# A change to a kernel

A Trainium2 kernel in Tile for eight cores. Each change is traced through the code before it is run; then its result is given, and at the end why.

## The inputs

From the reference program:

~~~python
D_MODEL = 1024
BATCH = 1
SEQ = 512
DEPTH = 1
HEAD_DIM = 64
DIFF_HEADS = 8
DIFF_VDIM = 2 * HEAD_DIM
NSA_HEADS = 16
NSA_GROUPS = 4
NSA_HPG = NSA_HEADS // NSA_GROUPS
CMP_BLOCK = 32
CMP_STRIDE = 16
CMP_HIDDEN = 256
SEL_BLOCK = 64
SEL_TOP = 16
WINDOW = 512
FORCED_SCORE = 1e4
D_FF = 4 * D_MODEL
ROPE_THETA = 10000.0
EPS = 1e-6
Q_BLOCK = 128
DIFF_QK = DIFF_HEADS * 2 * HEAD_DIM
DIFF_V = DIFF_HEADS * DIFF_VDIM
NSA_Q = NSA_HEADS * HEAD_DIM
NSA_KV = NSA_GROUPS * HEAD_DIM
NSA_GATE = NSA_HEADS * 3
MERGE_GATE = 2 * D_MODEL
COLUMN_SPLITS = (DIFF_QK, DIFF_QK, DIFF_V, NSA_Q, NSA_KV, NSA_KV, NSA_KV, NSA_KV, NSA_KV, NSA_KV, NSA_GATE, MERGE_GATE)
D_IN = DIFF_QK * 2 + DIFF_V + NSA_Q + 6 * NSA_KV + NSA_GATE + MERGE_GATE
kernel_name = "hybrid_diffattn_nsa_gated_block"
~~~

The reference program's inputs, by name, type and shape, before any split over the cores:

~~~text
x: bfloat16 [1, 512, 1024]
ln_mix_g: bfloat16 [1, 1024]
w_in: bfloat16 [1, 1024, 7728]
diff_q_norm_g: bfloat16 [1, 64]
diff_k_norm_g: bfloat16 [1, 64]
diff_lambda_q1: bfloat16 [1, 64]
diff_lambda_k1: bfloat16 [1, 64]
diff_lambda_q2: bfloat16 [1, 64]
diff_lambda_k2: bfloat16 [1, 64]
diff_subln_g: bfloat16 [1, 128]
nsa_q_norm_g: bfloat16 [1, 64]
nsa_k_norm_g: bfloat16 [1, 3, 64]
cmp_pos_k: bfloat16 [1, 32, 64]
cmp_pos_v: bfloat16 [1, 32, 64]
cmp_k_w1: bfloat16 [1, 2048, 256]
cmp_k_w2: bfloat16 [1, 256, 64]
cmp_v_w1: bfloat16 [1, 2048, 256]
cmp_v_w2: bfloat16 [1, 256, 64]
w_proj_diff: bfloat16 [1, 1024, 1024]
w_proj_nsa: bfloat16 [1, 1024, 1024]
w_out: bfloat16 [1, 1024, 1024]
ln_mlp_g: bfloat16 [1, 1024]
w_mlp_up: bfloat16 [1, 1024, 4096]
w_mlp_down: bfloat16 [1, 4096, 1024]
~~~

## The kernel

This version passes the check below.

~~~python
import numpy as np
from concourse import mybir
import concourse.bass as bass
BF = mybir.dt.bfloat16
F16 = mybir.dt.float16
F32 = mybir.dt.float32
ALU = mybir.AluOpType
ACTF = mybir.ActivationFunctionType
AX = mybir.AxisListType
GROUPS = [list(range(8))]
EPS = 1e-6
NEG = -1.0e30
LAMBDA_INIT = 0.2
NT = 4
NBANK = 6
FIN_PE = 3
EVAC_ACT = [[0, 0, 1], [1, 0, 0], [0, 1, 0], [1, 1, 1]]
ORDER = """
g h0 g h1 h0 h1 h0 h2 h0 h1 h0 h2 q00 h3 h1 h2 h1 h2 h3 q00 v00 h2 v10 v00 q00 h3 v10 q00 q10 h3 q00 h3 v20 q10 q00 q10 ci v20 q10 q10 q10 q11 ci ci
v30 q11 q10 q11 v30 q01 q10 q11 q11 q30 q01 q01 q11 q01 q00 q11 q30 q01 hd0 q00 q11 q30 q01 q30 s00 hd0 hd1 s00 hd0 q30 q01 q21 q01 s00 hd1 s00 s00
v11 q21 lam hd1 s00 q30 s01 s00 q30 v11 q21 s00 lam q30 v31 v11 s01 q21 lam gt0 v11 s01 dc0 v31 s01 s01 hd1 dc0 q21 v31 s12 hd0 gt0 dc0 q21 s01 dc0
s12 v31 gt1 s01 gt0 s12 dc0 s12 s11 gt1 v01 s11 s12 s11 md0 v01 s11 v01 s01 v21 md0 v01 s02 s11 q20 s02 v21 gt1 s02 v21 s10 q31 s10 v21 s10 q20 s02
q20 q31 s02 q31 q20 s02 q21 q31 q20 s02 s10 s12 q31 s11 q21 s02 s10 s12 co s11 co s22 q31 q20 q31 s22 q20 q31 co q20 s10 s10 s10 s22 s31 dc1 s22 co
s22 s31 dc1 s20 co s31 s22 dc1 s31 s20 dc1 dc1 s31 s20 s22 s20 s23 s23 s20 s23 md1 s23 s23 s13 md1 s20 s13 s13 s03 s20 s13 s23 s13 s23 s20 s03 s03 s13
dc2 s21 s03 s03 s03 s21 dc2 s03 s21 s03 s13 s21 nc0 s30 s21 s32 s30 s12 nc0 s11 s21 dc2 s30 s21 nc0 s32 s30 s13 s31 nc1 s30 s31 s30 mn0 s32 s30 nc1
s21 mn0 s22 dc2 s32 nc1 s23 s30 dc2 nc2 s33 s32 s32 ot0 dc3 s32 s31 nc2 mn1 ot0 dc3 nc2 s33 md2 mn1 ot0 s32 dc3 md2 dc3 ot0 s33 ot0 s33 dc3 mn2 ot0
s33 s33 mn2 ot1 s33 s33 ot1 ml0 nc3 ot1 md3 ml0 nc3 ot1 md3 ot2 ml0 nc3 ml0 ot1 ot2 ot1 ot2 ml0 mn3 ml0 ml1 mn3 ml0 ot2 ml1 ot3 ot2 ot2 ml1 ot3 ml1
fn0 ot3 ot3 ml2 ot3 ot3 ml1 ml2 ml2 ml3 ml1 ml1 ml2 ml3 ml3 fn1 ml2 ml3 ml2 ml3 ml2 ml3 ml3 fn2 fn3 fn3
"""
def input_shard_spec():
    a = ("core_a", "core_b", "hbm")
    return {
        "w_mlp_up": (None, None, a),
        "w_mlp_down": (None, a, None),
        "w_proj_diff": (None, None, a),
        "w_proj_nsa": (None, None, a),
        "w_out": (None, None, a),
    }
def _tables():
    half = 32
    inv = (10000.0 ** (-np.arange(half, dtype=np.float32) / half)).astype(np.float32)
    pos = np.arange(512, dtype=np.float32)
    ang = pos[:, None] * inv[None, :]
    c, n = np.cos(ang), np.sin(ang)
    cs = np.stack([np.concatenate([c, c], 1), np.concatenate([-n, n], 1)], 1)
    cs = cs.reshape(4, 128, 2, 64).transpose(1, 0, 2, 3).astype(np.float16).copy()
    cen = np.arange(32, dtype=np.float32) * 16 + 15.5
    angc = cen[:, None] * inv[None, :]
    cc = np.concatenate([np.cos(angc), np.sin(angc)], 1).astype(np.float32)
    return cs, cc
def kernel(tc, ins, outs):
    nc = tc.nc
    V, A, P, T = nc.vector, nc.scalar, nc.gpsimd, nc.tensor
    cs_np, cc_np = _tables()
    cs_d = nc.inline_tensor(cs_np, name="ropecs")
    cc_d = nc.inline_tensor(cc_np, name="ropecc")
    from contextlib import ExitStack
    es = ExitStack()
    with es:
        cst = es.enter_context(tc.sbuf_pool(name="cst", bufs=1))
        wk = es.enter_context(tc.sbuf_pool(name="wk", bufs=4))
        psm = es.enter_context(tc.psum_pool(name="psm", bufs=1))
        def bank(name, tag="A", bufs=NBANK):
            return psm.tile([128, 512], F32, name=name, tag=tag, bufs=bufs)
        def bankT():
            return bank("pT")[:].bitcast(F16).rearrange("p (k n) -> p k n", k=8)
        pid = nc.sync.partition_id()
        grp = pid // 2
        A.preload_act_table_set("natural_log_exp_and_others")
        def bc(src, n):
            return src.broadcast_to([128, n])
        x = cst.tile([128, NT, 1024], BF, name="x")
        xd = ins["x"][0].rearrange("(t p) d -> p t d", p=128)
        grow = cst.tile([1, 1024], BF, name="grow")
        G = cst.tile([128, 8, 64], BF, name="G")
        cs = cst.tile([128, NT, 2, 64], F16, name="cs")
        W = ins["w_in"][0].rearrange("(k p) c -> p k c", p=128)
        wA = [cst.tile([128, 8, 256], BF, name=f"wA{i}") for i in range(2)]
        wV = [cst.tile([128, 8, 128], BF, name="wV0"), cst.tile([128, 8, 134], BF, name="wV1")]
        wC = cst.tile([128, 8, 128], BF, name="wC")
        wG = [cst.tile([128, 8, 128], BF, name=f"wG{i}") for i in range(2)]
        D = nc.sync.dma_start
        Q = nc.gpsimd.dma_start
        D(out=x[:, 0, :], in_=xd[:, 0, :])
        D(out=grow[:], in_=ins["ln_mix_g"][0:1, :])
        D(out=x[:, 1, :], in_=xd[:, 1, :])
        D(out=G[:, 0, :], in_=bc(ins["diff_q_norm_g"][0:1, :], 64))
        D(out=G[:, 2, :], in_=bc(ins["diff_k_norm_g"][0:1, :], 64))
        D(out=wA[0][:, :, 0:128], in_=W[:, :, bass.ds(pid * 128, 128)])
        D(out=G[:, 4, :], in_=bc(ins["nsa_q_norm_g"][0:1, :], 64))
        D(out=G[:, 6:8, :], in_=ins["nsa_k_norm_g"][0:1, 1:3, :].broadcast_to([128, 2, 64]))
        D(out=cs[:], in_=cs_d[:])
        D(out=x[:, 2, :], in_=xd[:, 2, :])
        D(out=wA[0][:, :, 128:256], in_=W[:, :, bass.ds(pid * 128 + 1024, 128)])
        D(out=x[:, 3, :], in_=xd[:, 3, :])
        D(out=wV[0][:], in_=W[:, :, bass.ds(pid * 128 + 2048, 128)])
        D(out=wC[:, :, 0:64], in_=W[:, :, bass.ds(grp * 64 + 4096, 64)])
        D(out=wC[:, :, 64:128], in_=W[:, :, bass.ds(grp * 64 + 4352, 64)])
        D(out=wA[1][:, :, 0:128], in_=W[:, :, bass.ds(pid * 128 + 3072, 128)])
        D(out=wA[1][:, :, 128:192], in_=W[:, :, bass.ds(grp * 64 + 4608, 64)])
        D(out=wA[1][:, :, 192:256], in_=W[:, :, bass.ds(grp * 64 + 5120, 64)])
        w1 = [cst.tile([128, 16, 256], BF, name=f"w1{i}") for i in range(2)]
        w2 = [cst.tile([128, 2, 64], BF, name=f"w2{i}") for i in range(2)]
        KX = [cst.tile([128, 16, 33], BF, name=f"KX{i}") for i in range(2)]
        pos = cst.tile([16, 2, 128], BF, name="pos")
        for i, sfx in enumerate("kv"):
            D(out=pos[:, i, :], in_=ins[f"cmp_pos_{sfx}"][0].rearrange("(j a) d -> j (a d)", a=2))
        for i, sfx in enumerate("kv"):
            D(out=w1[i][:], in_=ins[f"cmp_{sfx}_w1"][0].rearrange("(j p) h -> p j h", p=128))
        for i, sfx in enumerate("kv"):
            D(out=w2[i][:], in_=ins[f"cmp_{sfx}_w2"][0].rearrange("(m p) d -> p m d", p=128))
        D(out=wV[1][:, :, 0:64], in_=W[:, :, bass.ds(grp * 64 + 4864, 64)])
        D(out=wV[1][:, :, 64:128], in_=W[:, :, bass.ds(grp * 64 + 5376, 64)])
        D(out=wV[1][:, :, 128:134], in_=W[:, :, bass.ds(pid * 6 + 5632, 6)])
        gc = cst.tile([32, 64], BF, name="gc")
        D(out=gc[:], in_=ins["nsa_k_norm_g"][0, 0:1, :].broadcast_to([32, 64]))
        cc = cst.tile([32, 64], F32, name="cc")
        D(out=cc[:], in_=cc_d[:])
        lv = cst.tile([128, 4, 64], BF, name="lv")
        for i, n in enumerate(["diff_lambda_q1", "diff_lambda_k1", "diff_lambda_q2", "diff_lambda_k2"]):
            D(out=lv[:, i, :], in_=bc(ins[n][0:1, :], 64))
        slg = cst.tile([128, 1], BF, name="slg")
        D(out=slg[:], in_=ins["diff_subln_g"].rearrange("o d -> d o"))
        wpd = cst.tile([128, 8, 128], BF, name="wpd")
        wpn = cst.tile([128, 8, 128], BF, name="wpn")
        wo = cst.tile([128, 8, 128], BF, name="wo")
        wup = cst.tile([128, 8, 512], BF, name="wup")
        wdn = cst.tile([128, 4, 1024], BF, name="wdn")
        D(out=wG[0][:], in_=W[:, :, bass.ds(pid * 128 + 5680, 128)])
        D(out=wG[1][:], in_=W[:, :, bass.ds(pid * 128 + 6704, 128)])
        D(out=wpd[:], in_=ins["w_proj_diff"][0].rearrange("(k p) c -> p k c", p=128))
        D(out=wpn[:], in_=ins["w_proj_nsa"][0].rearrange("(k p) c -> p k c", p=128))
        xo = cst.tile([128, NT, 128], BF, name="xo")
        D(out=xo[:], in_=xd[:, :, bass.ds(pid * 128, 128)])
        D(out=wo[:], in_=ins["w_out"][0].rearrange("(k p) c -> p k c", p=128))
        mlgb = cst.tile([128, 128], BF, name="mlgb")
        D(out=mlgb[:], in_=ins["ln_mlp_g"][:, bass.ds(pid * 128, 128)].broadcast_to([128, 128]))
        D(out=wup[:], in_=ins["w_mlp_up"][0].rearrange("(k p) c -> p k c", p=128))
        D(out=wdn[:], in_=ins["w_mlp_down"][0].rearrange("(k p) c -> p k c", p=128))
        ident = cst.tile([128, 128], F16, name="ident")
        P.memset(ident[:], 1.0)
        P.affine_select(out=ident[:], in_=ident[:], pattern=[[-1, 128]], compare_op=ALU.is_equal, fill=0.0, base=0, channel_multiplier=1)
        ones1 = cst.tile([1, 128], BF, name="ones1")
        V.memset(ones1[:], 1.0)
        epsb = cst.tile([128, 1], F32, name="epsb")
        V.memset(epsb[:], EPS)
        b40 = cst.tile([128, 1], F32, name="b40")
        V.memset(b40[:], 40.0)
        mdiag = cst.tile([128, 128], BF, name="mdiag")
        P.memset(mdiag[:], 0.0)
        P.affine_select(out=mdiag[:], in_=mdiag[:], pattern=[[-1, 128]], compare_op=ALU.is_ge, fill=NEG, base=0, channel_multiplier=1)
        mcmp = cst.tile([128, NT, 31], BF, name="mcmp")
        P.memset(mcmp[:], 0.0)
        P.affine_select(out=mcmp[:], in_=mcmp[:], pattern=[[128, NT], [-16, 31]], compare_op=ALU.is_ge, fill=NEG, base=-31, channel_multiplier=1)
        for i in range(2):
            P.memset(KX[i][:, :, 31:33], 0.0)
        def rsqrt(out, ss, scale, parts=128):
            A.activation(out, ss, ACTF.Ln, scale=scale, bias=epsb[0:parts, :])
            A.activation(out, out, ACTF.Exp, scale=-0.5)
        gbc = cst.tile([128, 1024], BF, name="gbc")
        def gains():
            pg = [bank("mm"), bank("mm")]
            for h in range(2):
                T.matmul(pg[h][:], ones1[:], grow[:, h * 512:(h + 1) * 512], start=True, stop=True)
            yield
            for h in range(2):
                V.tensor_copy(gbc[:, h * 512:(h + 1) * 512], pg[h][:])
            yield
        for a in (0, 4):
            P.tensor_scalar(G[:, a, :], G[:, a, :], 0.125, None, ALU.mult)
        for a, b in ((1, 0), (3, 2), (5, 4)):
            P.tensor_copy(G[:, a, :], G[:, b, :])
        Gs = cst.tile([128, 8, 64], BF, name="Gs")
        P.tensor_copy(Gs[:, :, 0:32], G[:, :, 32:64])
        P.tensor_copy(Gs[:, :, 32:64], G[:, :, 0:32])
        Ct = [cst.tile([128, 512], F16, name=f"Ct{t}") for t in range(NT)]
        St = [cst.tile([128, 512], F16, name=f"St{t}") for t in range(NT)]
        def tables(t):
            e = P
            for o, g, i in ((Ct[t], G, 0), (St[t], Gs, 1)):
                e.tensor_tensor(o[:].rearrange("p (g d) -> p g d", d=64), g[:],
                                cs[:, t, i, :].unsqueeze(1).broadcast_to([128, 8, 64]), ALU.mult)
        hTs = [cst.tile([128, 4, 512], F16, name=f"hT{i}") for i in range(2)]
        def hT(k, tok=slice(0, 512)):
            return hTs[k // 4][:, k % 4, tok]
        def ht_tile(t):
            sq = wk.tile([128, 1024], BF, name="sqx", bufs=1)
            ss = wk.tile([128, 1], F32, name="ssx")
            A.activation(sq[:], x[:, t, :], ACTF.Square, accum_out=ss[:])
            rs = wk.tile([128, 1], F32, name="rsx")
            rsqrt(rs[:], ss[:], 1.0 / 1024)
            yield
            xn = wk.tile([128, 1024], F16, name="xn", bufs=2)
            V.tensor_scalar(xn[:], x[:, t, :], rs[:], None, ALU.mult)
            xg = wk.tile([128, 1024], F16, name="xg", bufs=2)
            V.tensor_tensor(xg[:], xn[:], gbc[:], ALU.mult)
            yield
            pt = [bankT(), bankT()]
            for k in range(8):
                T.transpose(pt[k // 4][:, k % 4, :], xg[:, k * 128:(k + 1) * 128], ident[:])
            yield
            V.tensor_copy(hTs[0][:, :, t * 128:(t + 1) * 128], pt[0][:, 0:4, :])
            yield
            A.copy(hTs[1][:, :, t * 128:(t + 1) * 128], pt[1][:, 0:4, :])
            yield
        qT = [cst.tile([128, 2, 512], F16, name="qT0"), cst.tile([128, 3, 512], F16, name="qT1")]
        v16 = [cst.tile([128, NT, 128], BF, name=f"v{i}") for i in range(2)]
        gates = cst.tile([128, NT, 6], F32, name="gates")
        def qk(t, h):
            tok = slice(t * 128, (t + 1) * 128)
            hs = slice(h * 256, (h + 1) * 256)
            pa = bank("mm")[:, 0:256]
            for k in range(8):
                T.matmul(pa, hT(k, tok), wA[h][:, k, :], start=k == 0, stop=k == 7)
            yield
            sq = wk.tile([128, 256], F32, name="sqq", bufs=3)
            A.activation(sq[:], pa, ACTF.Square)
            yield
            ss = wk.tile([128, 4], F32, name="ssq", bufs=4)
            V.tensor_reduce(ss[:], sq[:].rearrange("p (g d) -> p g d", d=64), axis=AX.X, op=ALU.add)
            yield
            rq = wk.tile([128, 4], F32, name="rq", bufs=4)
            rsqrt(rq[:], ss[:], 1.0 / 64)
            yield
            qn = wk.tile([128, 256], F16, name="qn", bufs=3)
            V.tensor_tensor(qn[:].rearrange("p (g d) -> p g d", d=64), pa.rearrange("p (g d) -> p g d", d=64),
                            rq[:].unsqueeze(2).broadcast_to([128, 4, 64]), ALU.mult)
            t1 = wk.tile([128, 256], F16, name="t1", bufs=3)
            t2 = wk.tile([128, 256], F16, name="t2", bufs=3)
            q4 = qn[:].rearrange("p (g h d) -> p g h d", h=2, d=32)
            s4 = St[t][:, hs].rearrange("p (g h d) -> p g h d", h=2, d=32)
            o4 = t2[:].rearrange("p (g h d) -> p g h d", h=2, d=32)
            P.tensor_tensor(o4[:, :, 1, :], q4[:, :, 0, :], s4[:, :, 1, :], ALU.mult)
            V.tensor_tensor(o4[:, :, 0, :], q4[:, :, 1, :], s4[:, :, 0, :], ALU.mult)
            V.tensor_tensor(t1[:], qn[:], Ct[t][:, hs], ALU.mult)
            yield
            rot = wk.tile([128, 256], F16, name="rot", bufs=4)
            V.tensor_tensor(rot[:], t1[:], t2[:], ALU.add)
            yield
            pt = bankT()
            T.transpose(pt[:, 0, :], rot[:, 0:128], ident[:])
            if h == 0:
                T.transpose(pt[:, 1, :], rot[:, 128:256], ident[:])
            else:
                for i in range(2):
                    src = rot[:, 128 + i * 64:192 + i * 64]
                    T.transpose(pt[0:64, 1 + i, :], src, ident[:])
                    T.transpose(pt[64:128, 1 + i, :], src, ident[:])
            yield
            A.copy(qT[h][:, :, tok], pt[:, 0:2 + h, :])
            yield
        def vproj(t, h):
            tok = slice(t * 128, (t + 1) * 128)
            n = 128 + 6 * h
            pb = bank("mm")
            for k in range(8):
                T.matmul(pb[:, 0:n], hT(k, tok), wV[h][:, k, :], start=k == 0, stop=k == 7)
            yield
            A.copy(v16[h][:, t, :], pb[:, 0:128])
            yield
            if h:
                th = wk.tile([128, 6], F32, name="thg")
                V.tensor_scalar(th[:], pb[:, 128:134], -40.0, None, ALU.max)
                yield
                A.activation(th[:], th[:], ACTF.Exp, scale=-1.0)
                A.activation(th[:], th[:], ACTF.Ln, bias=1.0)
                A.activation(gates[:, t, :], th[:], ACTF.Exp, scale=-1.0)
                yield
        nlam = cst.tile([128, 1], F32, name="nlam")
        slg8 = cst.tile([128, 1], F32, name="slg8")
        def lam():
            ljunk = cst.tile([128, 64], F32, name="ljunk")
            ls = cst.tile([128, 2], F32, name="ls")
            V.tensor_tensor_reduce(ljunk[:], lv[:, 0, :], lv[:, 1, :], 1.0, 0.0, ALU.mult, ALU.add, ls[:, 0:1])
            V.tensor_tensor_reduce(ljunk[:], lv[:, 2, :], lv[:, 3, :], 1.0, 0.0, ALU.mult, ALU.add, ls[:, 1:2])
            yield
            le = cst.tile([128, 2], F32, name="le")
            A.activation(le[:], ls[:], ACTF.Exp)
            yield
            V.scalar_tensor_tensor(nlam[:], le[:, 1:2], -LAMBDA_INIT, le[:, 0:1], ALU.add, ALU.subtract)
            V.tensor_scalar(slg8[:], slg[:], 1.0 - LAMBDA_INIT, None, ALU.mult)
            yield
        hid = [cst.tile([128, 2, 32], BF, name=f"hid{i}") for i in range(2)]
        vcm = cst.tile([64, 64], BF, name="vcm")
        kcT = cst.tile([128, 32], F16, name="kcT")
        kr = cst.tile([32, 128], F16, name="kr")
        def cmp_in():
            pkv = bank("mm")
            for k in range(8):
                T.matmul(pkv[:], wC[:, k, :], hT(k), start=k == 0, stop=k == 7)
            pp = bank("mm")
            for i in range(2):
                T.matmul(pp[:, i * 16:(i + 1) * 16], pos[:, i, :], ident[0:16, 0:16], start=True, stop=True)
            yield
            for i in range(2):
                V.tensor_copy(KX[i][:, :, 32], pp[:, i * 16:(i + 1) * 16])
            for i in range(2):
                for a in range(2):
                    src = pkv[i * 64:(i + 1) * 64, :].rearrange("p (n j a) -> p a j n", j=8, a=2)
                    V.tensor_copy(KX[i][a * 64:(a + 1) * 64, 0:8, 0:32], src[:, a])
                P.tensor_copy(KX[i][:, 8:16, 0:31], KX[i][:, 0:8, 1:32])
                yield
        def cmp_hid(i):
            ph = bank("mm")
            for m in range(2):
                for j in range(16):
                    T.matmul(ph[:, m * 64:m * 64 + 33], w1[i][:, j, m * 128:(m + 1) * 128], KX[i][:, j, :], start=j == 0, stop=j == 15)
            yield
            phv = ph[:, 0:128].rearrange("p (m n) -> p m n", m=2)
            pbias = wk.tile([128, 2], F32, name="pbias", bufs=2)
            V.tensor_copy(pbias[:], phv[:, :, 32])
            u = wk.tile([128, 2, 32], F32, name="gu", bufs=2)
            V.tensor_tensor(u[:], phv[:, :, 0:32], pbias[:].unsqueeze(2).broadcast_to([128, 2, 32]), ALU.add)
            u2 = wk.tile([128, 2, 32], F32, name="gu2", bufs=2)
            V.tensor_tensor(u2[:], u[:], u[:], ALU.mult)
            V.tensor_scalar(u2[:], u2[:], 0.044715, 1.0, ALU.mult, ALU.add)
            V.tensor_tensor(u2[:], u2[:], u[:], ALU.mult)
            V.tensor_scalar(u2[:], u2[:], -26.0, None, ALU.max)
            yield
            th = wk.tile([128, 2, 32], F32, name="gth", bufs=2)
            A.activation(th[:], u2[:], ACTF.Exp, scale=-2 * 0.7978845608028654)
            A.activation(th[:], th[:], ACTF.Ln, bias=1.0)
            A.activation(th[:], th[:], ACTF.Exp, scale=-1.0)
            yield
            V.tensor_tensor(hid[i][:], th[:], u[:], ALU.mult)
            yield
        def cmp_out():
            pc = [bank("mm"), bank("mm")]
            for i in range(2):
                for m in range(2):
                    T.matmul(pc[i][0:32, 0:64], hid[i][:, m, :], w2[i][:, m, :], start=m == 0, stop=m == 1)
            yield
            csq = wk.tile([32, 64], F32, name="csq", bufs=1)
            css = wk.tile([32, 1], F32, name="css", bufs=1)
            A.activation(csq[:], pc[0][0:32, 0:64], ACTF.Square, accum_out=css[:])
            crs = wk.tile([32, 1], F32, name="crs", bufs=1)
            rsqrt(crs[:], css[:], 1.0 / 64, 32)
            yield
            V.tensor_copy(vcm[0:32, :], pc[1][0:32, 0:64])
            kn = wk.tile([32, 64], F32, name="kn", bufs=1)
            V.scalar_tensor_tensor(kn[:], pc[0][0:32, 0:64], crs[:], gc[:], ALU.mult, ALU.mult)
            ka = wk.tile([32, 64], F32, name="ka", bufs=1)
            kb = wk.tile([32, 64], F32, name="kb", bufs=1)
            c2 = cc[:, 0:32].unsqueeze(1).broadcast_to([32, 2, 32])
            V.tensor_tensor(ka[:].rearrange("p (h d) -> p h d", h=2), kn[:].rearrange("p (h d) -> p h d", h=2), c2, ALU.mult)
            V.tensor_tensor(kb[:, 0:32], kn[:, 32:64], cc[:, 32:64], ALU.mult)
            V.tensor_tensor(kb[:, 32:64], kn[:, 0:32], cc[:, 32:64], ALU.mult)
            krv = kr[:].rearrange("p (d h e) -> p d h e", d=2, h=2)
            bca = lambda a: a.unsqueeze(1).broadcast_to([32, 2, 32])
            V.tensor_tensor(krv[:, :, 0, :], bca(ka[:, 0:32]), bca(kb[:, 0:32]), ALU.subtract)
            V.tensor_tensor(krv[:, :, 1, :], bca(ka[:, 32:64]), bca(kb[:, 32:64]), ALU.add)
            yield
            pt = bankT()
            T.transpose(pt[:, 0, 0:32], kr[:], ident[0:32, 0:32])
            yield
            V.tensor_copy(kcT[:], pt[:, 0, 0:32])
            yield
        sg = [cst.tile([128, 512], F16, name=f"sg{i}") for i in range(2)]
        def gate(i):
            pm = bank("mm")
            for k in range(8):
                T.matmul(pm[:], wG[i][:, k, :], hT(k), start=k == 0, stop=k == 7)
            yield
            e = wk.tile([128, 512], F32, name="ge", bufs=1)
            A.activation(e[:], pm[:], ACTF.Relu, bias=b40[:])
            yield
            A.activation(e[:], e[:], ACTF.Exp, scale=-1.0, bias=b40[:])
            A.activation(e[:], e[:], ACTF.Ln, bias=1.0)
            A.activation(sg[i][:], e[:], ACTF.Exp, scale=-1.0)
            yield
        YD = [cst.tile([128, 8, 128], BF, name=f"YD{t}") for t in range(NT)]
        YN = [cst.tile([128, 8, 128], BF, name=f"YN{t}") for t in range(NT)]
        MT = [x[:, t, :].rearrange("p (r c) -> p r c", r=8) for t in range(NT)]
        HT = [cst.tile([128, 8, 128], BF, name=f"HT{t}") for t in range(NT)]
        PR = [w1[t // 2][:].rearrange("p j h -> p (j h)")[:, t % 2 * 1040:t % 2 * 1040 + 1040].rearrange("p (s f) -> p s f", s=8) for t in range(NT)]
        def allgather(dst, src, stream):
            with tc.collective(replica_groups=GROUPS, shared_outs=[dst], sems=1, stream=stream) as c:
                (recv,) = c.sems
                inc = c.remote_dma_broadcast_einops(dst, src, remote_sem=recv, repeat="R p f -> S p R f")
                c.wait_inc(recv, inc, acquire=[dst])
        def alltoall(dst, src, stream):
            with tc.collective(replica_groups=GROUPS, shared_outs=[dst], sems=1, stream=stream) as c:
                (recv,) = c.sems
                inc = c.remote_dma_broadcast_einops(dst, src, remote_sem=recv, rearrange="R p (S f) -> S p R f")
                c.wait_inc(recv, inc, acquire=[dst])
        pc_ = {}
        ld_ = [cst.tile([128, 2], F32, name=f"ld{t}") for t in range(NT)]
        ln_ = [cst.tile([128, 6], F32, name=f"ln{t}") for t in range(NT)]
        po_ = {}
        def sc(t, pi):
            tok = slice(t * 128, (t + 1) * 128)
            n = (t + 1) * 128 if pi < 3 else 31
            q = qT[min(pi, 1)]
            s = [bank("S"), bank("S")]
            for i in range(2):
                r = slice(i * 64, (i + 1) * 64)
                if pi == 3:
                    k = kcT[r, 0:31]
                else:
                    k = qT[min(pi, 1)][r, max(pi, 1), 0:n]
                T.matmul(s[i][:, 0:n], q[r, 0, tok], k, start=True, stop=False)
            for i in range(2):
                if pi == 3:
                    T.matmul(s[i][:, 0:n], ident[:], mcmp[:, t, :], start=False, stop=True)
                else:
                    T.matmul(s[i][:, t * 128:n], ident[:], mdiag[:], start=False, stop=True)
            yield
            nm = [wk.tile([128, 1], F32, name="nm", bufs=8) for _ in range(2)]
            for i in range(2):
                V.tensor_reduce(nm[i][:], s[i][:, 0:n], axis=AX.X, op=ALU.max, negate=True)
                if pi == 3:
                    V.tensor_scalar(nm[i][:], nm[i][:], 1.0e20, None, ALU.min)
                yield
            p = wk.tile([128, 2, 32], F16, name="pc", bufs=2) if pi == 3 else wk.tile([128, 2, 512], F16, name="p", bufs=4)
            for i in range(2):
                A.activation(p[:, i, 0:n], s[i][:, 0:n], ACTF.Exp, bias=nm[i][:], accum_out=ln_[t][:, 2 * pi - 2 + i:2 * pi - 1 + i] if pi else ld_[t][:, i:i + 1])
                yield
            pt = bankT()
            if pi == 3:
                for i in range(2):
                    T.transpose(pt[0:31, i, :], p[:, i, 0:31], ident[:])
                yield
                pcs = wk.tile([31, 2, 128], F16, name="pcs", bufs=2)
                V.tensor_copy(pcs[:], pt[0:31, 0:2, :])
                yield
                pc_[t] = bank("pc")
                for i in range(2):
                    T.matmul(pc_[t][:, i * 64:(i + 1) * 64], pcs[:, i, :], vcm[0:31, :], start=True, stop=True)
                yield
                return
            m = t + 1
            for i in range(2):
                for kt in range(m):
                    T.transpose(pt[:, i * m + kt, :], p[:, i, kt * 128:(kt + 1) * 128], ident[:])
            yield
            pts = wk.tile([128, 8, 128], F16, name="ptd", bufs=2) if pi == 0 else wk.tile([128, 8, 128], F16, name="ptn", bufs=3)
            if EVAC_ACT[t][pi]:
                A.copy(pts[:, 0:2 * m, :], pt[:, 0:2 * m, :])
            else:
                V.tensor_copy(pts[:, 0:2 * m, :], pt[:, 0:2 * m, :])
            yield
            if (t, pi > 0) not in po_:
                po_[t, pi > 0] = bank("po", tag="pon" if pi else "pod", bufs=1)
            po = po_[t, pi > 0]
            w = 64 if pi else 128
            for i in range(2):
                o = po[:, max(pi - 1, 0) * 128 + i * w:max(pi - 1, 0) * 128 + (i + 1) * w]
                vs = slice((pi - 1) * 64, pi * 64) if pi else slice(0, 128)
                for kt in range(m):
                    T.matmul(o, pts[:, i * m + kt, :], v16[min(pi, 1)][:, kt, vs], start=kt == 0, stop=kt == t)
            yield
        def dcomb(t):
            po, l = po_[t, False], ld_[t]
            r = wk.tile([128, 2], F32, name="rd")
            V.tensor_scalar(r[:], l[:], 1e-30, None, ALU.max)
            V.reciprocal(r[:], r[:])
            nl = wk.tile([128, 1], F32, name="nl")
            V.tensor_scalar(nl[:], r[:, 1:2], nlam[:], None, ALU.mult)
            d1 = wk.tile([128, 128], F32, name="d1", bufs=2)
            V.tensor_scalar(d1[:], po[:, 0:128], r[:, 0:1], None, ALU.mult)
            od = wk.tile([128, 128], F32, name="od", bufs=3)
            V.scalar_tensor_tensor(od[:], po[:, 128:256], nl[:], d1[:], ALU.mult, ALU.add)
            yield
            dj = wk.tile([128, 128], F32, name="dj", bufs=1)
            dss = wk.tile([128, 1], F32, name="dss")
            A.activation(dj[:], od[:], ACTF.Square, accum_out=dss[:])
            drs = wk.tile([128, 1], F32, name="drs")
            rsqrt(drs[:], dss[:], 1.0 / 128)
            yield
            y = wk.tile([128, 128], F16, name="yd")
            V.tensor_scalar(y[:], od[:], drs[:], None, ALU.mult)
            yield
            pt = bankT()
            T.transpose(pt[:, 0, :], y[:], ident[:])
            yield
            yT = wk.tile([128, 128], BF, name="ydT")
            V.tensor_scalar(yT[:], pt[:, 0, :], slg8[:], None, ALU.mult)
            allgather(YD[t][:], yT[:], "yd")
            yield
        def ncomb(t):
            po, l, pc = po_[t, True], ln_[t], pc_[t]
            r = wk.tile([128, 6], F32, name="rn")
            V.tensor_scalar(r[:], l[:], 1e-30, None, ALU.max)
            V.reciprocal(r[:], r[:])
            gr = wk.tile([128, 3, 2], F32, name="gr")
            gv = gates[:, t, :].rearrange("p (h b) -> p b h", b=3)
            V.tensor_tensor(gr[:, 0:2, :], gv[:, 1:3, :], r[:, 0:4].rearrange("p (b h) -> p b h", b=2), ALU.mult)
            V.tensor_tensor(gr[:, 2, :], gv[:, 0, :], r[:, 4:6], ALU.mult)
            y = wk.tile([128, 128], F16, name="yn")
            for i in range(2):
                a1 = wk.tile([128, 64], F32, name="a1", bufs=2)
                V.tensor_scalar(a1[:], po[:, i * 64:i * 64 + 64], gr[:, 0, i:i + 1], None, ALU.mult)
                a2 = wk.tile([128, 64], F32, name="a2", bufs=2)
                V.scalar_tensor_tensor(a2[:], po[:, 128 + i * 64:192 + i * 64], gr[:, 1, i:i + 1], a1[:], ALU.mult, ALU.add)
                V.scalar_tensor_tensor(y[:, i * 64:i * 64 + 64], pc[:, i * 64:(i + 1) * 64], gr[:, 2, i:i + 1], a2[:], ALU.mult, ALU.add)
            yield
            pt = bankT()
            T.transpose(pt[:, 0, :], y[:], ident[:])
            yield
            yT = wk.tile([128, 128], BF, name="ynT")
            V.tensor_copy(yT[:], pt[:, 0, :])
            allgather(YN[t][:], yT[:], "yn")
            yield
        xm = [cst.tile([128, 128], F32, name=f"xm{t}") for t in range(NT)]
        prs = [cst.tile([128, 8, 130], BF, name=f"pr{t}") for t in range(NT)]
        aTs = {}
        md_ = {}
        def mix(t, i):
            tok = slice(t * 128, (t + 1) * 128)
            pp = bank("mm")
            w, Y = ((wpd, YD), (wpn, YN))[i]
            for k in range(8):
                T.matmul(pp[:, 0:128], w[:, k, :], Y[t][:, k, :], start=k == 0, stop=k == 7)
            yield
            m = wk.tile([128, 128], F32, name=f"mix{i}", bufs=4 - 2 * i)
            V.tensor_tensor(m[:], pp[:, 0:128], sg[i][:, tok], ALU.mult)
            if i == 0:
                md_[t] = m
            else:
                mT = wk.tile([128, 128], BF, name="mT")
                V.tensor_tensor(mT[:], md_[t][:], m[:], ALU.add)
                allgather(MT[t], mT[:], "m")
            yield
        def out(t):
            pr = prs[t]
            pq = bank("mm")
            T.matmul(pq[:, 0:128], ident[:], xo[:, t, :], start=True, stop=False)
            for k in range(8):
                T.matmul(pq[:, 0:128], MT[t][:, k, :], wo[:, k, :], start=False, stop=k == 7)
            yield
            hg = wk.tile([128, 128], F16, name="hg")
            V.tensor_tensor(hg[:], pq[:, 0:128], mlgb[:], ALU.mult)
            yield
            xss = wk.tile([128, 1], F32, name="xss")
            A.copy(xm[t][:], pq[:, 0:128])
            xj = wk.tile([128, 128], F32, name="xj", bufs=1)
            A.activation(xj[:], pq[:, 0:128], ACTF.Square, accum_out=xss[:])
            yield
            pt = bankT()
            T.transpose(pt[:, 0, :], hg[:], ident[:])
            yield
            hgT = wk.tile([128, 128], BF, name="hgT")
            V.tensor_copy(hgT[:], pt[:, 0, :])
            allgather(HT[t][:], hgT[:], "h")
            yield
            hi = wk.tile([128, 1], F32, name="hi")
            V.tensor_copy(pr[:, :, 128], xss[:].broadcast_to([128, 8]))
            V.tensor_copy(hi[:], pr[:, 0, 128:129])
            V.tensor_tensor(hi[:], xss[:], hi[:], ALU.subtract)
            V.tensor_copy(pr[:, :, 129], hi[:].broadcast_to([128, 8]))
            yield
        def mlp(t):
            pr = prs[t]
            pu = bank("mm")
            for m in range(4):
                for k in range(8):
                    T.matmul(pu[:, m * 128:(m + 1) * 128], wup[:, k, m * 128:(m + 1) * 128], HT[t][:, k, :], start=k == 0, stop=k == 7)
            yield
            rl = wk.tile([128, 512], BF, name="rl", bufs=2)
            A.activation(rl[:], pu[:], ACTF.Relu)
            yield
            aT = wk.tile([128, 512], BF, name="aT", bufs=2)
            V.tensor_tensor(aT[:], rl[:], rl[:], ALU.mult)
            yield
            pd = [bank("mm"), bank("mm")]
            for h in range(2):
                for m in range(4):
                    T.matmul(pd[h][:], aT[:, m * 128:(m + 1) * 128], wdn[:, m, h * 512:(h + 1) * 512], start=m == 0, stop=m == 3)
                yield
            V.tensor_copy(pr[:, 0:4, 0:128], pd[0][:].rearrange("p (s c) -> p s c", s=4))
            yield
            A.copy(pr[:, 4:8, 0:128], pd[1][:].rearrange("p (s c) -> p s c", s=4))
            alltoall(PR[t], pr[:].rearrange("p s f -> p (s f)"), "p")
            yield
        def fin(t):
            r2 = wk.tile([128, 1], F32, name="r2")
            if t < FIN_PE:
                q = PR[t]
                f4 = wk.tile([128, 4, 130], F32, name="f4", bufs=1)
                V.tensor_tensor(f4[:], q[:, 0:4, :], q[:, 4:8, :], ALU.add)
                f2 = wk.tile([128, 2, 130], F32, name="f2", bufs=1)
                V.tensor_tensor(f2[:], f4[:, 0:2, :], f4[:, 2:4, :], ALU.add)
                pf = wk.tile([128, 130], F32, name="f1", bufs=1)
                V.tensor_tensor(pf[:], f2[:, 0, :], f2[:, 1, :], ALU.add)
                V.tensor_tensor(r2[:], pf[:, 128:129], pf[:, 129:130], ALU.add)
            else:
                pf = bank("mm")
                for k in range(8):
                    T.matmul(pf[:, 0:130], ident[:], PR[t][:, k, :], start=k == 0, stop=k == 7)
                yield
                s2 = wk.tile([128, 2], F32, name="s2")
                V.tensor_copy(s2[:], pf[:, 128:130])
                V.tensor_tensor(r2[:], s2[:, 0:1], s2[:, 1:2], ALU.add)
            V.tensor_scalar(r2[:], r2[:], 1.0 / 1024, EPS, ALU.mult, ALU.add)
            V.reciprocal(r2[:], r2[:])
            ot = wk.tile([128, 128], BF, name="ot")
            V.scalar_tensor_tensor(ot[:], pf[:, 0:128], r2[:], xm[t][:], ALU.mult, ALU.add)
            OT = MT[t]
            allgather(OT, ot[:], "o")
            nc.sync.dma_start(out=outs[0][0, t * 128:(t + 1) * 128, :], in_=OT.rearrange("p r c -> p (r c)"))
            yield
        for t in range(NT):
            tables(t)
        chains = {"g": gains(), "lam": lam(), "ci": cmp_in(), "co": cmp_out()}
        for i in range(2):
            chains[f"hd{i}"] = cmp_hid(i)
            chains[f"gt{i}"] = gate(i)
        for t in range(NT):
            chains.update({f"h{t}": ht_tile(t), f"dc{t}": dcomb(t), f"nc{t}": ncomb(t), f"md{t}": mix(t, 0), f"mn{t}": mix(t, 1), f"ot{t}": out(t), f"ml{t}": mlp(t), f"fn{t}": fin(t)})
            for h in range(2):
                chains[f"q{t}{h}"] = qk(t, h)
                chains[f"v{t}{h}"] = vproj(t, h)
            for pi in range(4):
                chains[f"s{t}{pi}"] = sc(t, pi)
        E = mybir.EngineType
        with tc.manual_schedule(engines={E.PE, E.Activation, E.DVE}):
            for name in ORDER.split():
                next(chains[name])
~~~

## The check

Each version is built for the chip and then run in the instruction-level simulator with its race detector on. The run must end, and the outputs must be finite and agree with the reference within bounds. A version can fail by a data race, a semaphore race, a deadlock, NaN or inf, wrong values, a read of memory that it has not written, or a refusal by the build. The simulator fills memory that was never written with NaN and refuses most reads of bytes that still belong to an earlier tile. Tile gives a tile its slot at its first write; tiles of one tag take their slots in the order in which the code first writes them, while other ready work may be reordered; a deadlock over slots is found when the kernel is built. The race detector takes semaphore waits and drains, with what follows from them, as order. Queue order serves between TensorE's matmuls and transposes, except in the row-tile case below; on another engine it does not order a compute instruction's write after an earlier compute instruction's read, whatever the distance. It also counts as data races, when nothing orders them, two engines on one PSUM bank and 32-partition quadrant, reads included; two matmuls from different row tiles of one tiling mode into one bank and quadrant; and two Pool instructions in which different Q7 cores both read or both write the same 16 partitions, the cores being counted from each operand's start partition. A wait on an engine's compute instruction covers its earlier compute instructions. Most reads of SBUF or PSUM bytes last written under another tensor's name are refused, padding included.

## Change 1, to the kernel above

~~~diff
--- before.py
+++ after.py
@@ -14,17 +14,17 @@
 NT = 4
 NBANK = 6
 FIN_PE = 3
-EVAC_ACT = [[0, 0, 1], [1, 0, 0], [0, 1, 0], [1, 1, 1]]
+EVAC_ACT = [[0, 0, 0], [1, 1, 0], [1, 1, 1], [1, 1, 0]]
 ORDER = """
-g h0 g h1 h0 h1 h0 h2 h0 h1 h0 h2 q00 h3 h1 h2 h1 h2 h3 q00 v00 h2 v10 v00 q00 h3 v10 q00 q10 h3 q00 h3 v20 q10 q00 q10 ci v20 q10 q10 q10 q11 ci ci
-v30 q11 q10 q11 v30 q01 q10 q11 q11 q30 q01 q01 q11 q01 q00 q11 q30 q01 hd0 q00 q11 q30 q01 q30 s00 hd0 hd1 s00 hd0 q30 q01 q21 q01 s00 hd1 s00 s00
-v11 q21 lam hd1 s00 q30 s01 s00 q30 v11 q21 s00 lam q30 v31 v11 s01 q21 lam gt0 v11 s01 dc0 v31 s01 s01 hd1 dc0 q21 v31 s12 hd0 gt0 dc0 q21 s01 dc0
-s12 v31 gt1 s01 gt0 s12 dc0 s12 s11 gt1 v01 s11 s12 s11 md0 v01 s11 v01 s01 v21 md0 v01 s02 s11 q20 s02 v21 gt1 s02 v21 s10 q31 s10 v21 s10 q20 s02
-q20 q31 s02 q31 q20 s02 q21 q31 q20 s02 s10 s12 q31 s11 q21 s02 s10 s12 co s11 co s22 q31 q20 q31 s22 q20 q31 co q20 s10 s10 s10 s22 s31 dc1 s22 co
-s22 s31 dc1 s20 co s31 s22 dc1 s31 s20 dc1 dc1 s31 s20 s22 s20 s23 s23 s20 s23 md1 s23 s23 s13 md1 s20 s13 s13 s03 s20 s13 s23 s13 s23 s20 s03 s03 s13
-dc2 s21 s03 s03 s03 s21 dc2 s03 s21 s03 s13 s21 nc0 s30 s21 s32 s30 s12 nc0 s11 s21 dc2 s30 s21 nc0 s32 s30 s13 s31 nc1 s30 s31 s30 mn0 s32 s30 nc1
-s21 mn0 s22 dc2 s32 nc1 s23 s30 dc2 nc2 s33 s32 s32 ot0 dc3 s32 s31 nc2 mn1 ot0 dc3 nc2 s33 md2 mn1 ot0 s32 dc3 md2 dc3 ot0 s33 ot0 s33 dc3 mn2 ot0
-s33 s33 mn2 ot1 s33 s33 ot1 ml0 nc3 ot1 md3 ml0 nc3 ot1 md3 ot2 ml0 nc3 ml0 ot1 ot2 ot1 ot2 ml0 mn3 ml0 ml1 mn3 ml0 ot2 ml1 ot3 ot2 ot2 ml1 ot3 ml1
+g h0 g h1 h0 h2 h1 h0 h2 h1 h3 h0 h2 h1 h1 h3 h0 v10 h2 h3 h2 q10 v10 h3 h3 v20 q10 ci q10 v20 q10 q10 q11 q10 ci v30 ci q11 q01 v30 q11 q11 q30 q11
+q01 q01 q11 q10 q01 v00 q30 q01 q10 q11 v00 hd0 q11 q30 q01 q30 q30 q01 q21 q01 hd0 s01 q21 q30 s12 hd0 s01 q21 q30 s12 q30 q21 s01 hd1 s12 s01 q21
+s12 s01 lam v31 s12 hd1 v11 lam v31 s02 v11 v31 q21 hd1 s11 v11 s02 lam gt0 v31 s02 s11 v11 hd1 s02 s11 s02 hd0 s11 s11 s02 gt1 s02 gt0 gt0 co s01 v21
+co s01 s12 gt1 co q21 v21 q31 gt1 s12 co q00 v21 co q31 q21 q31 s13 v21 q20 s13 q31 s13 q00 q31 s13 v01 s13 q00 q20 q31 s23 q00 q20 s13 v01 s23 q20
+s02 s13 s01 s23 s11 q00 s23 s11 q20 q31 s23 q31 s22 v01 q00 v01 q20 s31 s22 s23 s22 q00 q00 s31 s22 q20 s23 q20 s31 s22 s31 s00 s22 s00 s31 s00 s00
+s20 s22 s20 s00 s20 s00 s03 s00 s20 s03 s00 s03 s20 dc0 s03 s10 s03 dc0 s21 s10 s10 s03 dc0 s10 s21 dc0 s10 s03 s21 s03 s10 nc0 s21 s20 s10 s20 s10
+dc0 s12 dc1 s21 s11 nc0 s13 s21 nc1 dc1 s20 md0 s21 s31 md0 s31 nc1 s22 dc1 s21 dc2 s30 s23 dc1 nc1 dc2 nc0 dc1 s30 s32 dc2 s30 dc2 dc2 s30 s32 mn0
+nc2 s30 s30 md1 s30 mn0 s31 s32 nc2 md2 md1 s30 s32 md2 nc2 mn1 dc3 s32 ot0 mn1 s33 dc3 s32 ot0 s33 ot0 mn2 s33 s32 s33 ot0 ot0 s33 s32 dc3 ot1 ot0
+mn2 s33 dc3 ot1 s33 ot1 dc3 s33 ml0 nc3 md3 ml0 nc3 ot1 md3 ot2 ml0 nc3 ml0 ot1 ot2 ot1 ot2 ml0 mn3 ml0 ml1 mn3 ml0 ot2 ml1 ot3 ot2 ot2 ml1 ot3 ml1
 fn0 ot3 ot3 ml2 ot3 ot3 ml1 ml2 ml2 ml3 ml1 ml1 ml2 ml3 ml3 fn1 ml2 ml3 ml2 ml3 ml2 ml3 ml3 fn2 fn3 fn3
 """
 def input_shard_spec():
@@ -373,16 +373,19 @@
         MT = [x[:, t, :].rearrange("p (r c) -> p r c", r=8) for t in range(NT)]
         HT = [cst.tile([128, 8, 128], BF, name=f"HT{t}") for t in range(NT)]
         PR = [w1[t // 2][:].rearrange("p j h -> p (j h)")[:, t % 2 * 1040:t % 2 * 1040 + 1040].rearrange("p (s f) -> p s f", s=8) for t in range(NT)]
+        last = []
+        def exchange(dst, src, stream, **pattern):
+            with tc.issue_after(last[-1]) if last else ExitStack():
+                with tc.collective(replica_groups=GROUPS, shared_outs=[dst], sems=1, stream=stream) as c:
+                    (recv,) = c.sems
+                    inc = c.remote_dma_broadcast_einops(dst, src, remote_sem=recv, **pattern)
+                    trigger = c.last_trigger.ins
+                    c.wait_inc(recv, inc, acquire=[dst])
+            last.append(trigger)
         def allgather(dst, src, stream):
-            with tc.collective(replica_groups=GROUPS, shared_outs=[dst], sems=1, stream=stream) as c:
-                (recv,) = c.sems
-                inc = c.remote_dma_broadcast_einops(dst, src, remote_sem=recv, repeat="R p f -> S p R f")
-                c.wait_inc(recv, inc, acquire=[dst])
+            exchange(dst, src, stream, repeat="R p f -> S p R f")
         def alltoall(dst, src, stream):
-            with tc.collective(replica_groups=GROUPS, shared_outs=[dst], sems=1, stream=stream) as c:
-                (recv,) = c.sems
-                inc = c.remote_dma_broadcast_einops(dst, src, remote_sem=recv, rearrange="R p (S f) -> S p R f")
-                c.wait_inc(recv, inc, acquire=[dst])
+            exchange(dst, src, stream, rearrange="R p (S f) -> S p R f")
         pc_ = {}
         ld_ = [cst.tile([128, 2], F32, name=f"ld{t}") for t in range(NT)]
         ln_ = [cst.tile([128, 6], F32, name=f"ln{t}") for t in range(NT)]
@@ -440,7 +443,7 @@
                 V.tensor_copy(pts[:, 0:2 * m, :], pt[:, 0:2 * m, :])
             yield
             if (t, pi > 0) not in po_:
-                po_[t, pi > 0] = bank("po", tag="pon" if pi else "pod", bufs=1)
+                po_[t, pi > 0] = psm.tile([128, 256], F32, name="po", tag="pon" if pi else "pod", bufs=1)
             po = po_[t, pi > 0]
             w = 64 if pi else 128
             for i in range(2):
@@ -475,7 +478,7 @@
             yield
             yT = wk.tile([128, 128], BF, name="ydT")
             V.tensor_scalar(yT[:], pt[:, 0, :], slg8[:], None, ALU.mult)
-            allgather(YD[t][:], yT[:], "yd")
+            allgather(YD[t][:], yT[:], f"yd{t % 2}")
             yield
         def ncomb(t):
             po, l, pc = po_[t, True], ln_[t], pc_[t]
@@ -499,7 +502,7 @@
             yield
             yT = wk.tile([128, 128], BF, name="ynT")
             V.tensor_copy(yT[:], pt[:, 0, :])
-            allgather(YN[t][:], yT[:], "yn")
+            allgather(YN[t][:], yT[:], f"yn{t % 2}")
             yield
         xm = [cst.tile([128, 128], F32, name=f"xm{t}") for t in range(NT)]
         prs = [cst.tile([128, 8, 130], BF, name=f"pr{t}") for t in range(NT)]
@@ -519,7 +522,7 @@
             else:
                 mT = wk.tile([128, 128], BF, name="mT")
                 V.tensor_tensor(mT[:], md_[t][:], m[:], ALU.add)
-                allgather(MT[t], mT[:], "m")
+                allgather(MT[t], mT[:], f"m{t % 2}")
             yield
         def out(t):
             pr = prs[t]
@@ -541,7 +544,7 @@
             yield
             hgT = wk.tile([128, 128], BF, name="hgT")
             V.tensor_copy(hgT[:], pt[:, 0, :])
-            allgather(HT[t][:], hgT[:], "h")
+            allgather(HT[t][:], hgT[:], f"h{t % 2}")
             yield
             hi = wk.tile([128, 1], F32, name="hi")
             V.tensor_copy(pr[:, :, 128], xss[:].broadcast_to([128, 8]))
@@ -570,7 +573,7 @@
             V.tensor_copy(pr[:, 0:4, 0:128], pd[0][:].rearrange("p (s c) -> p s c", s=4))
             yield
             A.copy(pr[:, 4:8, 0:128], pd[1][:].rearrange("p (s c) -> p s c", s=4))
-            alltoall(PR[t], pr[:].rearrange("p s f -> p (s f)"), "p")
+            alltoall(PR[t], pr[:].rearrange("p s f -> p (s f)"), f"p{t % 2}")
             yield
         def fin(t):
             r2 = wk.tile([128, 1], F32, name="r2")
@@ -596,12 +599,18 @@
             ot = wk.tile([128, 128], BF, name="ot")
             V.scalar_tensor_tensor(ot[:], pf[:, 0:128], r2[:], xm[t][:], ALU.mult, ALU.add)
             OT = MT[t]
-            allgather(OT, ot[:], "o")
+            allgather(OT, ot[:], f"o{t % 2}")
             nc.sync.dma_start(out=outs[0][0, t * 128:(t + 1) * 128, :], in_=OT.rearrange("p r c -> p (r c)"))
             yield
         for t in range(NT):
             tables(t)
-        chains = {"g": gains(), "lam": lam(), "ci": cmp_in(), "co": cmp_out()}
+        def busy(n):
+            while True:
+                for _ in range(n):
+                    T.matmul(filler, ident[:], ident[:], start=True, stop=True)
+                yield
+        chains = {f"f{n}": busy(n) for n in (1, 2, 4, 8)}
+        chains.update({"g": gains(), "lam": lam(), "ci": cmp_in(), "co": cmp_out()})
         for i in range(2):
             chains[f"hd{i}"] = cmp_hid(i)
             chains[f"gt{i}"] = gate(i)
~~~

### Trace

1. The diff, hunk by hunk.
 - `EVAC_ACT`: chooses ACT or DVE for the `pts` copies.
 - `ORDER`: permutes the steps on PE, ACT and DVE. It touches the order of first writes in every rotating tag: `A` (6 banks), `p` (4), `ptn` (3), `ptd` (2), `pcs` (2), `pon` and `pod` (1 each).
 - `exchange`: replaces the bodies of both collectives, and puts `tc.issue_after(last[-1])` around each one after the first.
 - `po`: becomes `[128, 256]` F32 under the same tags.
 - Streams: `yd`, `yn`, `m`, `h`, `p`, `o` each split in two by `t % 2`.
 - `busy(n)`: new generators `f1`, `f2`, `f4`, `f8`.

2. `EVAC_ACT`: both branches copy `pt[:, 0:2 * m, :]` into `pts`, F16 to F16. PSUM is readable from either engine and the destination is SBUF. The values do not change, so this closes.

3. `po` width: with `w = 64` and pi = 2, i = 1, the columns are 192 to 256. With pi = 0, i = 1 they are 128 to 256. The readers stop at `po[:, 128 + i * 64:192 + i * 64]`, which is 256. PSUM tiles are padded to one bank, so the total remains 6 + 1 + 1 = 8 banks.

4. `busy`: `filler` is defined nowhere printed. Does that raise an error? A generator body runs only on `next`, and no `f1`, `f2`, `f4` or `f8` token stands in `ORDER` (`fn0` to `fn3` are the other chains). The name is never looked up.

5. The edges follow trace order, so they form no cycle among themselves. The insides of `c.last_trigger` and of the stream names are not printed. For the first call `ExitStack()` is imported within `kernel` and serves as an empty context.

6. `ORDER`, early data and banks. Step effects: `h` takes 2 banks at step 3 and returns them at steps 4 and 5. `q` holds one over steps 1 to 5 and one over 7 to 8. `sc` takes 2 at step 1, returns them at 4 and 5, and takes `pt` at 6, returned at 7.
 - First trips: g 2, then 0. After h0(3), h1(3), h0(4), h2(3) there are 5 live. After h3(5) one is left, the q10 bank.
 - Middle: at q30(7) the live banks are q21, two of s01, two of s12 and one `pt`, which is 6 of 6. q30(8) returns one before hd1(1) takes it.
 - At s13(6) the live ones are q00, q20, v01, two of s23 and `pt`, again 6. s13(7) returns one before s11(6).
 - At q00(7): two of s22, two of s31, the s23 `pt` and its own make 6, and q00(8) follows.
 No count exceeds 6 as far as s03(7).

7. Sources before readers: s01(1) follows q01(8); s12(1) follows q11(8); co(1) follows hd0(4) and hd1(4); s13(1) follows co(5), which writes `kcT`. s02(8) reads `v16[1]` for t = 0 after v01(2). s00(1) follows q00(8). All stand in order.

8. `p` and `ptn`. `p` is first written at step 4 and last read at step 6: s01, s12, s02, s11 make 4 of 4, and s02(6), s01(6), s12(6), s11(6) come before s22(4), s31(4), s00(4). `ptn` is written at step 7 and read at step 8: s02, s01, s12 make 3. s02(8) and s01(8) precede s11(7), and s22(7) brings it back to 3 with s12 and s11. No excess up to there.

9. `pcs` has `bufs=2`: `pcs = wk.tile([31, 2, 128], F16, name="pcs", bufs=2)`. It is first written in step 7 of a pi = 3 chain, `V.tensor_copy(pcs[:], pt[0:31, 0:2, :])`, and last read in step 8 by `T.matmul(pc_[t]..., pcs[:, i, :], vcm[0:31, :]...)`. Can three be live at once? Counting tokens:
 - s13: steps 1 to 6 stand in the fourth line of `ORDER`, step 7 is the second token of the fifth. Its eighth token is in the seventh line, after `s11 nc0`.
 - s23: steps 1 and 2 are in the fourth line, 3 to 7 in the fifth. Its eighth is in the seventh line, after `dc2 s30`.
 - s03: all eight are in the sixth line. The seventh is in `s10 s03 s21`, the eighth in `s21 s03 s10`.
 So s13(7) takes slot 0 and s23(7) takes slot 1, and s03(7) writes a third `pcs` while s13(8) and s23(8) have not been issued.

10. Is the step count right? `sc` with pi = 3 yields after the score matmuls (1), after each `nm` (2, 3), after each Exp (4, 5), after the transposes (6), after the `pcs` copy (7) and after the `pc` matmul (8). Eight tokens per chain agree with this.
 In the old order s23(7) held one slot, s03(7) the other, s03(8) came before s13(7), and so two was the peak. The constant agrees with the passing code, and the new order reaches three.

11. Does the wait resolve? s03(7) on DVE needs a slot returned by s13(8) or s23(8), both TensorE matmuls. s03(8), also on TensorE, reads the `pcs` of s03(7).
 PE is in `tc.manual_schedule(engines={E.PE, E.Activation, E.DVE})`, so s03(8) precedes s13(8) and s23(8) there. The cycle is: s03(7) waits for s13(8) or s23(8), these stand behind s03(8), and s03(8) waits for s03(7).

12. Could the matmuls of s13(8) be taken early as ready work? They first write `pc_[t] = bank("pc")`, a tile of tag `A`. Tiles of one tag are first written in code order, and the `pc` bank of s03(8) precedes those of s13(8) and s23(8) in that tag. The bank of s03(8) cannot be written before its `pcs` exists. The cycle holds by that rule too, with no reliance on how strictly the manual schedule is kept.

13. Remaining places. `pod`: s00(8), then dc0(1), then s10(8), in order. `pon`: s02(8) and s01(8), then nc0(1) in the sixth line, then s12(8) in the seventh. nc0(1) reads `pc_[0]` after s03(8). Neither adds a fault.

14. Weighing. The collective's ordering and the new streams rest on lines that are not printed and show no cycle of their own. The `pcs` demand of three tiles on two slots is certain on every schedule and would be found while slots are assigned, before any data moves. The forecast is a slot deadlock at build.

Verdict before the run: it deadlocks (chance of passing: 4 in 100).

### Result

The version deadlocked.

~~~text
concourse.bass_interp.DeadlockException: Deadlock detected!
Tile pcs_1132 (needed by I-1133, InstTensorCopy from kernel.py::427) is waiting for a slot of tag 'pcs' (without tag= or offset=, a tile's tag is its name) of pool 'wk' (bufs=2); all of that tag's slots are held by pcs_1022, pcs_945.
If the tiles on a line above must be live at the same time, raise bufs= for their tag or give some of them another tag.
Core 0, ins I-1134, InstTensorReduce from kernel.py::413 deadlocked waiting for instruction I-1133, InstTensorCopy from kernel.py::427 to start in instruction I-1134
Core 0, ins I-1136, InstMatmult from kernel.py::431 deadlocked waiting for instruction I-1133, InstTensorCopy from kernel.py::427 to complete in instruction I-1136
Core 0, ins I-1137, InstMatmult from kernel.py::431 deadlocked waiting for instruction I-1133, InstTensorCopy from kernel.py::427 to complete in instruction I-1137
Core 0, ins I-1137, InstMatmult from kernel.py::431 deadlocked waiting for instruction I-1136, InstMatmult from kernel.py::431 to start in instruction I-1137
Core 0, ins I-1139, InstMatmult from kernel.py::437 deadlocked waiting for instruction I-1136, InstMatmult from kernel.py::431 to start in instruction I-1139
Core 0, ins I-1139, InstMatmult from kernel.py::437 deadlocked waiting for instruction I-1137, InstMatmult from kernel.py::431 to start in instruction I-1139
Core 0, ins I-1140, InstMatmult from kernel.py::437 deadlocked waiting for instruction I-1139, InstMatmult from kernel.py::437 to start in instruction I-1140
Core 0, ins I-1141, InstMatmult from kernel.py::437 deadlocked waiting for instruction I-1140, InstMatmult from kernel.py::437 to start in instruction I-1141
Core 0, ins I-1141, InstMatmult from kernel.py::437 deadlocked waiting for instruction I-1136, InstMatmult f
~~~

## Trying a fix

Steps 9 to 12 found it: pcs_1132 is the pcs of s03(7), I-1133 its copy, and pcs_945 and pcs_1022 are those of s13 and s23. Issuing s13(8) before s03(7) returns pcs_945, with no third buffer; no other tag exceeds its count.

~~~diff
--- before.py
+++ after.py
@@ -22,6 +22,6 @@
 co s01 s12 gt1 co q21 v21 q31 gt1 s12 co q00 v21 co q31 q21 q31 s13 v21 q20 s13 q31 s13 q00 q31 s13 v01 s13 q00 q20 q31 s23 q00 q20 s13 v01 s23 q20
 s02 s13 s01 s23 s11 q00 s23 s11 q20 q31 s23 q31 s22 v01 q00 v01 q20 s31 s22 s23 s22 q00 q00 s31 s22 q20 s23 q20 s31 s22 s31 s00 s22 s00 s31 s00 s00
-s20 s22 s20 s00 s20 s00 s03 s00 s20 s03 s00 s03 s20 dc0 s03 s10 s03 dc0 s21 s10 s10 s03 dc0 s10 s21 dc0 s10 s03 s21 s03 s10 nc0 s21 s20 s10 s20 s10
-dc0 s12 dc1 s21 s11 nc0 s13 s21 nc1 dc1 s20 md0 s21 s31 md0 s31 nc1 s22 dc1 s21 dc2 s30 s23 dc1 nc1 dc2 nc0 dc1 s30 s32 dc2 s30 dc2 dc2 s30 s32 mn0
+s20 s22 s20 s00 s20 s00 s03 s00 s20 s03 s00 s03 s20 dc0 s03 s10 s03 dc0 s21 s10 s10 s03 dc0 s10 s21 dc0 s10 s13 s03 s21 s03 s10 nc0 s21 s20 s10 s20 s10
+dc0 s12 dc1 s21 s11 nc0 s21 nc1 dc1 s20 md0 s21 s31 md0 s31 nc1 s22 dc1 s21 dc2 s30 s23 dc1 nc1 dc2 nc0 dc1 s30 s32 dc2 s30 dc2 dc2 s30 s32 mn0
 nc2 s30 s30 md1 s30 mn0 s31 s32 nc2 md2 md1 s30 s32 md2 nc2 mn1 dc3 s32 ot0 mn1 s33 dc3 s32 ot0 s33 ot0 mn2 s33 s32 s33 ot0 ot0 s33 s32 dc3 ot1 ot0
 mn2 s33 dc3 ot1 s33 ot1 dc3 s33 ml0 nc3 md3 ml0 nc3 ot1 md3 ot2 ml0 nc3 ml0 ot1 ot2 ot1 ot2 ml0 mn3 ml0 ml1 mn3 ml0 ot2 ml1 ot3 ot2 ot2 ml1 ot3 ml1
~~~

With s13(8) ahead of s03(7), pcs peaks at two. The bank of pc_[1] is held from that point: tag A reaches 6 of 6 at s10(6), then nc0(1) returns one, and the rest of the order never exceeds 6. ptn peaks at 3, ptd at 2, p within 4, and SBUF does not grow. The remaining risk is the exchange ordering and the split streams, whose inner lines are not printed. Chance of passing: 82 in 100.

The patched version passed the check.

The run confirms that moving the `s13` token before s03(7) closes the build's deadlock, and that the `exchange` ordering and split streams pass in the simulator; the patched version was not run on a chip. The patch cures the fault and adds no instruction. It gives up part of the new order: s13(8) no longer comes late, so its `A` bank is taken earlier and is live from there until nc1(1). Raising `pcs` to `bufs=3` would also meet the demand of three, but it was not run.

## Why change 1 failed

A rotating tag needs as many slots as it has tiles live together in the issue order, where no earlier tile's last read can be issued until the next tile is written: a token that last reads an earlier one must not stand behind work that waits for the token that writes one tile more. TensorE is in `tc.manual_schedule`, so no matmul behind s03(8) can return the slot that s03(7) needs. Before the change, `bufs=2` was enough because s03(7) and s03(8) both stood between s23(7) and s13(7), which kept the peak at two.

On a chip. The build stops while the instructions are being ordered, so no program exists and nothing reaches a chip.

The trace in hindsight. The forecast was right, and by the right cause. Steps 9 to 11 decided it. Step 1 overreaches with "every rotating tag": `pc`, `nm`, `qn`, `od` and others rotate too and are missing from its list. It is also false for `ptd`, `pon` and `pod`: their tiles are first written in the order t = 0 to 3 both before and after the change.

Step 5 rested on left-out lines (`c.last_trigger`, the stream handling). Step 6 asserts "No count exceeds 6 as far as s03(7)" with only some peaks written out; they recount to 5 on the first trips and to 6 at the other three.

The patched version keeps the collectives, the streams, the `po` shape and the order except for one `s13` token, so the result settles those doubts for the simulator.

To carry over. When a change reorders a manual schedule, recount for every rotating tag the tiles live between first write and last read, small tags such as `pcs` included. When all slots of a tag are held, a token that frees one must stand ahead of the token that needs the next, or at least ahead, on its own engine, of all work that waits for that token.
